# A change to a kernel

A Trainium2 kernel in Tile for eight cores. Each change is traced through the code before it is run; then its result is given, and at the end why.

## The inputs

From the reference program:

~~~python
D_MODEL = 1024
BATCH = 1
SEQ = 1024
DEPTH = 1
CHUNK = 64
Q_BLOCK = 128
HEAD_DIM = 64
SB_HEADS = D_MODEL // 256
SB_WIDTH = SB_HEADS * HEAD_DIM
RET_HEADS = D_MODEL // 128
RET_WIDTH = RET_HEADS * HEAD_DIM
CONV_WIDTH = D_MODEL - SB_WIDTH - RET_WIDTH
CONV_KERNEL = 31
D_FF = 4 * D_MODEL
EPS = 1e-6
ROPE_BASE = 10000.0
IN_COLS = 3 * SB_WIDTH + 4 * RET_WIDTH + 2 * CONV_WIDTH
kernel_name = "hybrid_sb_retention_conformer_block"
_first_inputs = setup_float32
_narrow_inputs = setup_float32
_drawn_inputs = setup_float32
def setup_float32(seed: int = 0) -> dict:
    key = jax.random.key(0)
    ks = jax.random.split(key, 16)
    f32 = jnp.float32
    nrm = lambda k, shape, s: jax.random.normal(k, shape, f32) * s
    return {
        "x": nrm(ks[0], (BATCH, SEQ, D_MODEL), 1.0),
        "mix_norm_g": 1.0 + nrm(ks[1], (DEPTH, D_MODEL), 0.02),
        "w_in": nrm(ks[2], (DEPTH, D_MODEL, IN_COLS), D_MODEL ** -0.5),
        "sb_q_norm_g": 1.0 + nrm(ks[3], (DEPTH, HEAD_DIM), 0.02),
        "sb_k_norm_g": 1.0 + nrm(ks[4], (DEPTH, HEAD_DIM), 0.02),
        "ret_norm_g": 1.0 + nrm(ks[5], (DEPTH, RET_WIDTH), 0.02),
        "conv_pw_b": nrm(ks[6], (DEPTH, 2 * CONV_WIDTH), 0.02),
        "conv_dw_w": nrm(ks[7], (DEPTH, CONV_KERNEL, CONV_WIDTH), CONV_KERNEL ** -0.5),
        "conv_dw_b": nrm(ks[8], (DEPTH, CONV_WIDTH), 0.02),
        "conv_ln_g": 1.0 + nrm(ks[9], (DEPTH, CONV_WIDTH), 0.02),
        "conv_ln_b": nrm(ks[10], (DEPTH, CONV_WIDTH), 0.02),
        "w_out": nrm(ks[11], (DEPTH, D_MODEL, D_MODEL), D_MODEL ** -0.5),
        "mlp_norm_g": 1.0 + nrm(ks[12], (DEPTH, D_MODEL), 0.02),
        "w_ff1": nrm(ks[13], (DEPTH, D_MODEL, D_FF), D_MODEL ** -0.5),
        "w_ff2": nrm(ks[14], (DEPTH, D_FF, D_MODEL), D_FF ** -0.5),
    }
def setup_float32(seed=0):
    import zlib
    import numpy as np
    out = dict(_first_inputs(seed))
    spreads = {}
    factors = {'mix_norm_g': 2.794,
     'sb_q_norm_g': 34.904,
     'sb_k_norm_g': 43.478,
     'ret_norm_g': 18.833,
     'conv_pw_b': 8.0,
     'conv_dw_b': 15.591,
     'conv_ln_g': 64.0,
     'conv_ln_b': 64.0,
     'mlp_norm_g': 10.447}
    for name, (base, spread) in spreads.items():
        noise = np.random.default_rng([zlib.crc32(name.encode()), seed]).standard_normal(out[name].shape)
        drawn = base * np.exp(spread * noise) if base else spread * noise
        out[name] = __import__('jax').numpy.asarray(drawn.astype(out[name].dtype))
    for name, factor in factors.items():
        out[name] = (out[name] * factor).astype(out[name].dtype)
    return out
def setup_float32(seed=0):
    out = dict(_narrow_inputs(seed))
    wider = {'sb_q_norm_g': 10.31,
     'sb_k_norm_g': 11.25,
     'ret_norm_g': 3.67,
     'conv_ln_g': 4.12,
     'conv_ln_b': 4.04}
    for name, times in wider.items():
        mean = out[name].mean()
        out[name] = (mean + times * (out[name] - mean)).astype(out[name].dtype)
    return out
def setup_float32(seed=0):
    import zlib
    import numpy as np
    out = dict(_drawn_inputs(seed))
    spreads = {}
    factors = {}
    for name, (base, spread) in spreads.items():
        noise = np.random.default_rng([zlib.crc32(name.encode()), seed]).standard_normal(out[name].shape)
        drawn = base * np.exp(spread * noise) if base else spread * noise
        out[name] = __import__('jax').numpy.asarray(drawn.astype(out[name].dtype))
    for name, factor in factors.items():
        out[name] = (out[name] * factor).astype(out[name].dtype)
    return out
def setup_inputs():
    return {k: jnp.asarray(v).astype(jnp.bfloat16) for k, v in setup_float32(0).items()}
~~~

## The kernel

This version passes the check below. Lines that stand in the diff are not repeated here, as marked.

~~~python
from contextlib import ExitStack
import numpy as np
import ml_dtypes
from concourse import bass, mybir
BF = mybir.dt.bfloat16
F32 = mybir.dt.float32
# ... lines 7 to 13 stand in the diff
def _tables():
    bf = ml_dtypes.bfloat16
    T = 1024
    p = np.arange(64)
    inv = 1.0 / (10000.0 ** np.linspace(0.0, 1.0, 32))
    ang = np.arange(T)[None, :] * inv[p // 2][:, None]
    scale = np.concatenate([np.ones(64), np.full(64, 0.125)])[:, None]
    rot_c = np.concatenate([np.cos(ang)] * 2) * scale
    rot_s = np.concatenate([np.sin(ang)] * 2) * scale
    rot = np.stack([rot_c, rot_s], axis=1)
    ident = np.eye(128)
    perm = np.zeros((128, 128))
    for i in range(64):
        perm[2 * i + 1, 2 * i] = -1.0
        perm[2 * i, 2 * i + 1] = 1.0
    i = np.arange(128)
    tri = (i[:, None] > i[None, :]).astype(float)
    ones = np.ones((128, 128))
    mean64 = np.zeros((128, 128))
    mean64[:64, :64] = 1.0 / 64
    mean64[64:, 64:] = 1.0 / 64
    mats = np.stack([ident, perm, tri, ones, mean64, ones / 1024.0, ones / 256.0], axis=1)
    diag = (i[:, None] < i[None, :]).astype(float)
    m0 = np.stack([diag, np.zeros((128, 128))], axis=1)
    m1 = np.stack([np.ones((128, 128)), diag], axis=1)
    masks = np.stack([m0, m1] * 4)
    dec = np.zeros((8, 128, 2, 128))
    sc = np.zeros((8, 128, 4), np.float32)
    for h in range(8):
        lg = np.log(1.0 - 2.0 ** (-5.0 - h))
        rel = i[None, :] - i[:, None]
        dec[h, :, 0] = np.where(rel >= 0, np.exp(lg * np.maximum(rel, 0)), 0.0)
        dec[h, :, 1] = np.exp(lg * (i + 1.0))[None, :]
# ... lines 47 to 53 stand in the diff
    x = ins["x"][0]
    w_in = ins["w_in"][0]
    w_out = ins["w_out"][0]
# ... lines 57 to 118 stand in the diff
            SP.dma_start(out=wo_h[:, :, two, :], in_=w_out[0:256, :].rearrange("(h p) d -> p h d", p=64))
        SP.dma_start(out=wo[:, 8:10, :], in_=w_out[768:1024, :].rearrange("(s p) d -> p s d", p=128))
# ... lines 121 to 263 stand in the diff
                cs = slice((4 * h + c) * 128, (4 * h + c) * 128 + 128)
                PE.matmul(m[:, c * 128 : c * 128 + 128], lhsT=rk[:, cs], rhs=rq[:, cs], start=True, stop=True)
            V.tensor_tensor(
# ... lines 267 to 313 stand in the diff
            s0 = (j // 2) * 128
            t = bank()
            PE.matmul(t[:, s0:512], lhsT=tri, rhs=sp[j][:, s0:512], start=True, stop=True)
            if S is not None:
# ... lines 318 to 324 stand in the diff
            if j:
# ... lines 326 to 405 stand in the diff
                d = 4 * g + q
                o = m[:, q * 128 : q * 128 + 128]
                for n, s in enumerate((8, 9, 0, 1, 2, 3, 4, 5, 6, 7)):
                    r = ycv[:, s - 8, :] if s >= 8 else every[:, s, :]
# ... lines 410 to 450 stand in the diff
            fin = fin_all[:, 8 * c0 : 8 * c1].rearrange("p (r f) -> p r f", r=8)
            with tc.collective(replica_groups=GROUP, shared_outs=[fin], sems=1) as cc:
                (recv,) = cc.sems
                inc = cc.remote_dma_broadcast_einops(fin, yo[:, c0:c1], remote_sem=recv, repeat="R p f -> S p R f")
                cc.wait_inc(recv, inc, acquire=[fin])
            SP.dma_start(out=out_v[:, :, c0:c1], in_=fin)
~~~

## The check

Each version is built for the chip and then run in the instruction-level simulator with its race detector on. The run must end, and the outputs must be finite and agree with the reference within bounds. A version can fail by a data race, a semaphore race, a deadlock, NaN or inf, wrong values, a read of memory that it has not written, or a refusal by the build. The simulator fills memory that was never written with NaN and refuses most reads of bytes that still belong to an earlier tile. Tile gives a tile its slot at its first write; tiles of one tag take their slots in the order in which the code first writes them, while other ready work may be reordered; a deadlock over slots is found when the kernel is built.

## Change 1, to the kernel above

~~~diff
--- before.py
+++ after.py
@@ -7,7 +7,6 @@
 AF = mybir.ActivationFunctionType
 OP = mybir.AluOpType
 GROUP = [list(range(8))]
-PAD = 32
 EPS = 1e-6
 def input_shard_spec():
     return {}
@@ -47,7 +46,14 @@
         sc[h, :, 0] = np.exp(lg * (127.0 - i))
         sc[h, :, 1] = np.exp(lg * 128.0)
         sc[h, :, 2] = 0.0 if h == 0 else 1.0
-    return rot.astype(bf), mats.astype(bf), masks.astype(bf), dec.astype(bf), sc
+    lo, hi = np.float32(EPS).astype(bf), None
+    hi = (np.float32(EPS) - lo.astype(np.float32)).astype(bf)
+    epsm = np.zeros((128, 2, 128))
+    epsm[:, 0, :] = lo.astype(np.float64) / 1024.0
+    epsm[:, 1, :] = hi.astype(np.float64) / 1024.0
+    mats = np.concatenate([mats, epsm], axis=1)
+    core = np.concatenate([masks, dec], axis=2)
+    return rot.astype(bf), mats.astype(bf), core.astype(bf), sc
 def kernel(tc, ins, outs):
     nc = tc.nc
     V, A, G, PE, SP = nc.vector, nc.scalar, nc.gpsimd, nc.tensor, nc.sync
@@ -57,62 +63,79 @@
     w_ff1 = ins["w_ff1"][0]
     w_ff2 = ins["w_ff2"][0]
     out = outs[0][0]
-    rot_d, mats_d, masks_d, dec_d, sc_d = [
-        nc.inline_tensor(t, name=n)
-        for t, n in zip(_tables(), ("t_rot", "t_mats", "t_masks", "t_dec", "t_sc"))
+    rot_d, mats_d, core_d, sc_d = [
+        nc.inline_tensor(t, name=n) for t, n in zip(_tables(), ("t_rot", "t_mats", "t_core", "t_sc"))
     ]
     pid = nc.partition_id()
     par = pid % 2
     hid = pid // 2
+    prev = (pid + 7) % 8
+    HI = slice(64, 128)
+    LO = slice(0, 64)
     with ExitStack() as stack:
-        pp = stack.enter_context(tc.psum_pool(name="ps", bufs=8))
-        late = stack.enter_context(tc.sbuf_pool(name="keep", bufs=1))
-        early = ExitStack()
-        sb = early.enter_context(tc.sbuf_pool(name="early", bufs=1))
+        pp = stack.enter_context(tc.psum_pool(name="ps", bufs=1))
+        sb = stack.enter_context(tc.sbuf_pool(name="keep", bufs=1))
         def bank(dtype=F32):
-            return pp.tile([128, 512 if dtype == F32 else 1024], dtype, tag="bank", name="bank")
+            return pp.tile([128, 512 if dtype == F32 else 1024], dtype, tag="bank", name="bank", bufs=6)
+        def acc():
+            return pp.tile([128, 512], F32, tag="acc", name="acc", bufs=2)
+        def tile(name, shape, dtype=BF, **kw):
+            return sb.tile(shape, dtype, name=name, **kw)
+        def slot(tag, name, shape, dtype=BF):
+            return sb.tile(shape, dtype, tag=tag, name=name)
+        class Arena:
+            def __init__(self, tag):
+                self.t, self.n = slot(tag, "a_" + tag, [128, 4096]), 0
+            def take(self, shape, dtype=BF):
+                n = int(np.prod(shape[1:])) * (2 if dtype == F32 else 1)
+                ap = self.t[0 : shape[0], self.n : self.n + n]
+                self.n += n
+                assert self.n <= 4096
+                if dtype == F32:
+                    ap = ap.bitcast(F32)
+                if len(shape) == 3:
+                    ap = ap.rearrange("p (a b) -> p a b", a=shape[1])
+                return ap
+        m1, m2, m3, m4, m5, m6, m7 = [Arena(t) for t in ("s_w24", "s_w25", "s_w26", "s_w27", "s_f", "s_y", "s_w12")]
+        w_src = w_in.rearrange("(k p) c -> p k c", p=128)
+        wr_src = w_in[:, 768:2816].rearrange("(k p) (c r e) -> p k c r e", p=128, c=4, e=64)
+        ws_src = w_in[:, 0:768].rearrange("(k p) (c r e) -> p k c r e", p=128, c=3, e=64)
+        xT = slot("s_x", "xT", [128, 8, 1024])
+        wg = slot("s_w", "wg", [128, 8, 8, 64])
+        vga = tile("vga", [16, 128])
+        vec = tile("vec", [128, 128])
+        mats = tile("mats", [128, 9, 128])
+        G.dma_start(out=mats[:], in_=mats_d[:])
+        G.dma_start(out=vga[0:8, :], in_=ins["mix_norm_g"][0].rearrange("(k p) -> k p", p=128))
+        G.dma_start(out=vga[8:16, :], in_=ins["mlp_norm_g"][0].rearrange("(k p) -> k p", p=128))
+        for k in range(8):
+            SP.dma_start(out=wg[:, k, 0:4, :], in_=wr_src[:, k, :, bass.ds(pid, 1), :].squeeze(2))
+            A.dma_start(out=wg[:, k, 4:6, :], in_=ws_src[:, k, 1:3, bass.ds(hid, 1), :].squeeze(2))
+            if k in (0, 1, 2, 4):
+                ks = slice(k, (1, 2, 4, 4, 8)[k])
+                A.dma_start(out=wg[:, ks, 6, :], in_=ws_src[:, ks, 0, bass.ds(hid, 1), :].squeeze(2))
+            SP.dma_start(out=xT[:, k, :], in_=x[:, k * 128 : (k + 1) * 128], transpose=True)
+        V.memset(vec[64:128, :], 0.0)
+        G.dma_start(out=vec[0:62, :], in_=ins["conv_dw_w"][0].rearrange("t (k p) -> (t k) p", p=128))
+        G.dma_start(out=vec[96:100, :], in_=ins["conv_pw_b"][0].rearrange("(k p) -> k p", p=128))
+        G.dma_start(out=vec[100:102, :], in_=ins["conv_dw_b"][0].rearrange("(k p) -> k p", p=128))
+        G.dma_start(out=vec[102:104, :], in_=ins["conv_ln_g"][0].rearrange("(k p) -> k p", p=128))
+        G.dma_start(out=vec[104:106, :], in_=ins["conv_ln_b"][0].rearrange("(k p) -> k p", p=128))
+        G.dma_start(out=vec[106:107, 64:128], in_=ins["sb_q_norm_g"][:])
+        G.dma_start(out=vec[107:108, 64:128], in_=ins["sb_k_norm_g"][:])
+        G.dma_start(out=vec[108:109, 0:64], in_=ins["ret_norm_g"][:, bass.ds(pid * 64, 64)])
+        core = tile("core", [128, 4, 128])
+        A.dma_start(out=core[:], in_=core_d[bass.ds(pid, 1)][0])
+        sc = tile("sc", [128, 4], F32)
+        A.dma_start(out=sc[:], in_=sc_d[bass.ds(pid, 1)][0])
         A.preload_act_table_set("natural_log_exp_and_others")
-        w_raw = sb.tile([128, 8, 448], BF, name="w_raw")
-        w_src = w_in.rearrange("(k p) c -> p k c", p=128)
-        cols = (
-            (0, 768, pid), (64, 1280, pid), (128, 2304, pid), (192, 256, hid),
-            (256, 1792, pid), (320, 512, hid), (384, 0, hid),
-        )
-        xT = sb.tile([128, 8, PAD + 1024], BF, name="xT")
-        V.memset(xT[:, :, 0:PAD], 0.0)
-        vec = sb.tile([91, 128], BF, name="vec")
-        V.memset(vec[64:91, :], 0.0)
-        mats = late.tile([128, 7, 128], BF, name="mats")
-        for half in range(2):
-            for o, base, idx in cols:
-                A.dma_start(
-                    out=w_raw[:, 4 * half : 4 * half + 4, o : o + 64],
-                    in_=w_src[:, 4 * half : 4 * half + 4, bass.ds(base + idx * 64, 64)],
-                )
-        G.dma_start(out=mats[:], in_=mats_d[:])
-        for n, (key, rows) in enumerate((("mix_norm_g", 0), ("mlp_norm_g", 8))):
-            G.dma_start(out=vec[rows : rows + 8, :], in_=ins[key][0].rearrange("(k p) -> k p", p=128))
-        G.dma_start(out=vec[16:20, :], in_=ins["conv_pw_b"][0].rearrange("(k p) -> k p", p=128))
-        G.dma_start(out=vec[20:22, :], in_=ins["conv_dw_b"][0].rearrange("(k p) -> k p", p=128))
-        G.dma_start(out=vec[22:24, :], in_=ins["conv_ln_g"][0].rearrange("(k p) -> k p", p=128))
-        G.dma_start(out=vec[24:26, :], in_=ins["conv_ln_b"][0].rearrange("(k p) -> k p", p=128))
-        G.dma_start(out=vec[26:88, :], in_=ins["conv_dw_w"][0].rearrange("t (k p) -> (t k) p", p=128))
-        G.dma_start(out=vec[88:89, 64:128], in_=ins["sb_q_norm_g"][:])
-        G.dma_start(out=vec[89:90, 64:128], in_=ins["sb_k_norm_g"][:])
-        G.dma_start(out=vec[90:91, 0:64], in_=ins["ret_norm_g"][:, bass.ds(pid * 64, 64)])
-        for k in range(8):
-            SP.dma_start(out=xT[:, k, PAD:], in_=x[:, k * 128 : (k + 1) * 128], transpose=True)
-        rot = sb.tile([128, 2, 1024], BF, name="rot")
-        G.dma_start(out=rot[:], in_=rot_d[:])
-        masks = sb.tile([128, 2, 128], BF, name="masks")
-        G.dma_start(out=masks[:], in_=masks_d[bass.ds(pid, 1)][0])
-        dec = sb.tile([128, 2, 128], BF, name="dec")
-        G.dma_start(out=dec[:], in_=dec_d[bass.ds(pid, 1)][0])
-        sc = late.tile([128, 4], F32, name="sc")
-        G.dma_start(out=sc[:], in_=sc_d[bass.ds(pid, 1)][0])
-        w_cv = late.tile([128, 8, 512], BF, name="w_cv")
+        w_cv = slot("s_cv", "w_cv", [128, 8, 512])
         SP.dma_start(out=w_cv[:], in_=w_src[:, :, 2816:3328])
-        wo = late.tile([128, 10, 1024], BF, name="wo")
+        rot = m7.take([128, 2, 1024])
+        SP.dma_start(out=rot[:], in_=rot_d[:])
+        masks, dec = core[:, 0:2, :], core[:, 2:4, :]
+        ident, perm, tri, ones, mean64, mean1024, mean256, eps_hi, eps_lo = [mats[:, n, :] for n in range(9)]
+        wo = tile("wo", [128, 10, 1024])
         SP.dma_start(out=wo[0:64, 0:8, :], in_=w_out[256:768, :].rearrange("(s p) d -> p s d", p=64))
         wo_h = wo[64:128, 0:8, :].rearrange("p (h two) d -> p h two d", two=2)
         for two in range(2):
@@ -121,143 +144,168 @@
         w1_src = w_ff1.rearrange("(k p) f -> p k f", p=128)
         w2_src = w_ff2.rearrange("(k p) d -> p k d", p=128)
         w1 = []
-        def load_w1(pool, c):
-            w1.append(pool.tile([128, 8, 512], BF, name=f"w1_{c}"))
-            SP.dma_start(out=w1[c][:], in_=w1_src[:, :, c * 512 : (c + 1) * 512])
-        for c in range(4):
-            load_w1(late, c)
-        ident, perm, tri, ones, mean64, mean1024, mean256 = [mats[:, n, :] for n in range(7)]
+        for c in range(2):
+            w1.append(tile(f"w1_{c}", [128, 8, 512])[:])
+            SP.dma_start(out=w1[c], in_=w1_src[:, :, c * 512 : (c + 1) * 512])
+        eps = tile("eps", [128, 1], F32)
+        V.memset(eps[:], EPS)
         vps = bank(BF)
-        PE.transpose(vps[:, 0:91], vec[0:91, :], ident[0:91, 0:91])
-        cv = sb.tile([128, 91], F32, name="cv")
-        V.tensor_copy(cv[:], vps[:, 0:91])
-        eps = late.tile([128, 1], F32, name="eps")
-        V.memset(eps[:], EPS)
-        mix_g, mlp_g = cv[:, 0:8], cv[:, 8:16]
-        gq = late.tile([128, 4], F32, name="gq")
-        V.tensor_scalar(gq[:, 0:1], cv[:, 88:89], 0.125, None, op0=OP.mult)
-        V.tensor_scalar(gq[:, 1:3], cv[:, 18:20], -1.0, None, op0=OP.mult)
-        V.tensor_scalar(gq[:, 3:4], cv[:, 90:91], 0.5, None, op0=OP.mult)
-        wg = w_raw
-        for k in range(8):
-            V.tensor_scalar(wg[:, k, :], w_raw[:, k, :], mix_g[:, k : k + 1], None, op0=OP.mult)
-        sq = sb.tile([128, 1, 1024], BF, name="sq")
-        for k in range(8):
-            if k == 0:
-                V.tensor_tensor(sq[:, 0, :], xT[:, k, PAD:], xT[:, k, PAD:], OP.mult)
-            else:
-                sqk = sb.tile([128, 1024], BF, name="sqk", bufs=2)
-                V.tensor_tensor(sqk[:], xT[:, k, PAD:], xT[:, k, PAD:], OP.mult)
-                V.tensor_tensor(sq[:, 0, :], sq[:, 0, :], sqk[:], OP.add)
-        x_blk = xT[:, :, PAD:].rearrange("p k (s a t) -> p k s a t", a=2, t=128)
-        xq = []
-        for k in range(8):
-            xq.append(sb.tile([128, 512], BF, name="xq", bufs=4))
-            V.tensor_copy(
-                xq[k][:].rearrange("p (s a t) -> p s a t", a=1, t=128), x_blk[:, k, :, bass.ds(par, 1), :]
-            )
+        PE.transpose(vps[:, 0:16], vga[:, :], ident[0:16, 0:16])
+        gv = tile("gv", [128, 16], F32)
+        V.tensor_copy(gv[:], vps[:, 0:16])
+        mix_g, mlp_g = gv[:, 0:8], gv[:, 8:16]
+        x_blk = xT[:].rearrange("p k (s a t) -> p k s a t", a=2, t=128)
+        xq = slot("s_xq", "xq", [128, 8, 512])
+        sqs = m3.take([128, 1024])
+        sqks = [m3.take([128, 1024]) for _ in range(2)]
+        p_v = [acc(), acc()]
         p_rqk = [bank(), bank()]
         p_gk = [bank(), bank()]
         p_q = bank()
-        p_v = [bank(), bank()]
-        def proj_k(k):
+        for k in range(8):
+            V.tensor_scalar(wg[:, k, 0:7, :], wg[:, k, 0:7, :], mix_g[:, k : k + 1], None, op0=OP.mult)
+            V.tensor_copy(
+                xq[:, k, :].rearrange("p (s a t) -> p s a t", a=1, t=128), x_blk[:, k, :, bass.ds(par, 1), :]
+            )
+            if k == 0:
+                A.activation(sqs[:], xT[:, 0, :], AF.Square)
+            else:
+                sqk = sqks[k % 2]
+                A.activation(sqk[:], xT[:, k, :], AF.Square)
+                V.tensor_tensor(sqs[:], sqs[:], sqk[:], OP.add)
             for h in range(2):
-                xs = xT[:, k, PAD + 512 * h : PAD + 512 * h + 512]
-                PE.matmul(p_gk[h][:], lhsT=wg[:, k, 128:256], rhs=xs, start=k == 0, stop=k == 7)
-            PE.matmul(p_q[64:128, :], lhsT=wg[:, k, 384:448], rhs=xq[k][:], start=k == 0, stop=k == 7)
+                xs = xT[:, k, 512 * h : 512 * h + 512]
+                PE.matmul(p_gk[h][:], lhsT=wg[:, k, 3:5, :], rhs=xs, start=k == 0, stop=k == 7)
+            PE.matmul(p_q[HI, :], lhsT=wg[:, k, 6, :], rhs=xq[:, k, :], start=k == 0, stop=k == 7)
             for h in range(2):
-                xs = xT[:, k, PAD + 512 * h : PAD + 512 * h + 512]
-                PE.matmul(p_rqk[h][:], lhsT=wg[:, k, 0:128], rhs=xs, start=k == 0, stop=k == 7)
+                xs = xT[:, k, 512 * h : 512 * h + 512]
+                PE.matmul(p_rqk[h][:], lhsT=wg[:, k, 0:2, :], rhs=xs, start=k == 0, stop=k == 7)
             for b in range(8):
                 PE.matmul(
                     p_v[b // 4][:, (b % 4) * 128 : (b % 4) * 128 + 128],
-                    lhsT=xT[:, k, PAD + b * 128 : PAD + b * 128 + 128],
-                    rhs=wg[:, k, 256:384],
+                    lhsT=xT[:, k, b * 128 : b * 128 + 128],
+                    rhs=wg[:, k, 2:6:3, :],
                     start=(k == 0 and b % 4 == 0),
                     stop=True,
                     skip_group_check=True,
                 )
-        for k in range(8):
-            proj_k(k)
-        rs = sb.tile([128, PAD + 1024], F32, name="rs")
-        V.memset(rs[:, 0:PAD], 1.0)
+        vpb = bank(BF)
+        PE.transpose(vpb[:, 0:128], vec[:, :], ident)
+        cv = tile("cv", [128, 128], F32)
+        V.tensor_copy(cv[:], vpb[:, 0:128])
+        cdw, pw_b, dw_b, ln_g, ln_b = cv[:, 0:62], cv[:, 96:100], cv[:, 100:102], cv[:, 102:104], cv[:, 104:106]
+        sbq_g, sbk_g, ret_g = cv[HI, 106:107], cv[HI, 107:108], cv[LO, 108:109]
+        npg = tile("npg", [128, 2], F32)
+        V.tensor_scalar(npg[:], pw_b[:, 2:4], -1.0, None, op0=OP.mult)
+        V.tensor_scalar(sbq_g, sbq_g, 0.125, None, op0=OP.mult)
+        diag = [slot(f"s_dg{c}", f"diag{c}", [128, 31, 128]) for c in range(2)]
+        cdw_v = cdw.rearrange("p (t c) -> p t c", c=2)
+        for c in range(2):
+            G.tensor_tensor(
+                diag[c][:], ident.unsqueeze(1).broadcast_to([128, 31, 128]),
+                cdw_v[:, :, c : c + 1].broadcast_to([128, 31, 128]), OP.mult,
+            )
+        rs = m1.take([128, 1024], F32)
+        sqq = m5.take([128, 512])
+        V.tensor_copy(
+            sqq[:].rearrange("p (s a t) -> p s a t", a=1, t=128),
+            sqs[:].rearrange("p (s a t) -> p s a t", a=2, t=128)[:, :, bass.ds(par, 1), :],
+        )
         for h in range(2):
             ms = bank()
-            PE.matmul(ms[:], lhsT=mean1024, rhs=sq[:, 0, 512 * h : 512 * h + 512], start=True, stop=True)
-            lt = sb.tile([128, 512], F32, name="lt", bufs=2)
+            PE.matmul(ms[:], lhsT=mean1024, rhs=sqs[:, 512 * h : 512 * h + 512], start=True, stop=True)
+            lt = tile("lt", [128, 512], F32, bufs=2)
             A.activation(lt[:], ms[:], AF.Ln, bias=eps[:])
-            A.activation(rs[:, PAD + 512 * h : PAD + 512 * h + 512], lt[:], AF.Exp, scale=-0.5)
+            A.activation(rs[:, 512 * h : 512 * h + 512], lt[:], AF.Exp, scale=-0.5)
         msn = bank()
         for b in range(8):
-            PE.matmul(msn[:, b : b + 1], lhsT=sq[:, 0, b * 128 : b * 128 + 128], rhs=mean1024[:, 0:1], start=b == 0, stop=True, skip_group_check=True)
-        rsn = sb.tile([128, 8], F32, name="rsn")
+            PE.matmul(msn[:, b : b + 1], lhsT=sqs[:, b * 128 : b * 128 + 128], rhs=mean1024[:, 0:1], start=b == 0, stop=True, skip_group_check=True)
+        rsn = tile("rsn", [128, 8], F32)
         A.activation(rsn[:], msn[:, 0:8], AF.Ln, bias=eps[:])
         A.activation(rsn[:], rsn[:], AF.Exp, scale=-0.5)
-        rs_blk = rs[:, PAD:].rearrange("p (s a t) -> p s a t", a=2, t=128)
-        HI = slice(64, 128)
-        LO = slice(0, 64)
-        qk0 = sb.tile([128, 1536], BF, name="qk0")
-        for h in range(2):
-            V.tensor_tensor(qk0[HI, 512 * h : 512 * h + 512], p_gk[h][HI, :], rs[HI, PAD + 512 * h : PAD + 512 * h + 512], OP.mult)
-        V.tensor_tensor(
-            qk0[HI, 1024:1536].rearrange("p (s a t) -> p s a t", a=1, t=128),
-            p_q[HI, :].rearrange("p (s a t) -> p s a t", a=1, t=128),
-            rs_blk[HI, :, bass.ds(par, 1), :],
-            OP.mult,
-        )
-        qk2 = sb.tile([128, 1536], BF, name="qk2")
-        V.tensor_tensor(qk2[HI, :], qk0[HI, :], qk0[HI, :], OP.mult)
-        qk_n = sb.tile([128, 1536], BF, name="qk_n")
+        e2 = tile("e2", [128, 1], F32)
+        V.memset(e2[:], EPS * EPS)
+        qk2 = m2.take([128, 1536])
+        qk_n = m2.take([128, 1536])
+        srcs = [p_gk[0], p_gk[1], p_q]
         for c in range(3):
-            m = bank()
-            rinv = sb.tile([128, 512], F32, name="rinv", bufs=2)
+            A.activation(qk2[HI, 512 * c : 512 * c + 512], srcs[c][HI, :], AF.Square)
+        for c in range(3):
+            m = bank()
             cs = slice(512 * c, 512 * c + 512)
-            PE.matmul(m[HI, :], lhsT=mean64[HI, HI], rhs=qk2[HI, cs], start=True, stop=True)
-            lt = sb.tile([128, 512], F32, name="lt", bufs=2)
-            A.activation(lt[HI, :], m[HI, :], AF.Ln, bias=eps[HI, :])
+            sx = sqs[:, cs] if c < 2 else sqq[:]
+            PE.matmul(m[HI, :], lhsT=eps_hi[:, 0:64], rhs=sx, start=True, stop=False)
+            PE.matmul(m[HI, :], lhsT=eps_lo[:, 0:64], rhs=sx, start=False, stop=False)
+            PE.matmul(m[HI, :], lhsT=mean64[HI, HI], rhs=qk2[HI, cs], start=False, stop=True)
+            lt = tile("lt", [128, 512], F32, bufs=2)
+            rinv = tile("rinv", [128, 512], F32, bufs=2)
+            A.activation(lt[HI, :], m[HI, :], AF.Ln, bias=e2[HI, :])
             A.activation(rinv[HI, :], lt[HI, :], AF.Exp, scale=-0.5)
-            gsc = cv[HI, 89:90] if c < 2 else gq[HI, 0:1]
-            V.scalar_tensor_tensor(qk_n[HI, cs], qk0[HI, cs], gsc, rinv[HI, :], op0=OP.mult, op1=OP.mult)
+            gsc = sbk_g if c < 2 else sbq_g
+            V.scalar_tensor_tensor(qk_n[HI, cs], srcs[c][HI, :], gsc, rinv[HI, :], op0=OP.mult, op1=OP.mult)
         kn = qk_n[HI, 0:1024]
         qn = qk_n[HI, 1024:1536]
-        v = sb.tile([128, 8, 128], BF, name="v")
+        rqk = m7.take([128, 1024])
+        for h in range(2):
+            V.tensor_tensor(rqk[:, 512 * h : 512 * h + 512], p_rqk[h][:], rs[:, 512 * h : 512 * h + 512], OP.mult)
+        rg = m2.take([64, 1024])
+        for h in range(2):
+            V.tensor_tensor(rg[:, 512 * h : 512 * h + 512], p_gk[h][LO, :], rs[LO, 512 * h : 512 * h + 512], OP.mult)
+        v = m3.take([128, 8, 128])
         for b in range(8):
             V.tensor_scalar(v[:, b, :], p_v[b // 4][:, (b % 4) * 128 : (b % 4) * 128 + 128], rsn[:, b : b + 1], None, op0=OP.mult)
-        sp, nl = [None] * 8, [None] * 8
+        xc = m5.take([128, 8, 160])
+        V.tensor_copy(xc[:, :, 32:160], xT[:, :, bass.ds(pid * 128, 128)])
+        V.tensor_copy(xc[:, :, 0:32], xT[:, :, bass.ds(prev * 128 + 96, 32)])
+        rsc = tile("rsc", [128, 160], F32)
+        V.tensor_copy(rsc[:, 32:160], rs[:, bass.ds(pid * 128, 128)])
+        V.tensor_copy(rsc[:, 0:32], rs[:, bass.ds(prev * 128 + 96, 32)])
+        xo = tile("xo", [128, 8, 128])
+        G.tensor_copy(xo[:], xc[:, :, 32:160])
+        xcg = m5.take([128, 8, 160])
+        V.tensor_tensor(xcg[:], xc[:], mix_g.unsqueeze(2).broadcast_to([128, 8, 160]), OP.mult)
+        sp_all = slot("s_w22", "sp_all", [128, 8, 512])
+        nl_all = slot("s_w23", "nl_all", [128, 8, 512])
+        sp = [sp_all[:, j, :] for j in range(8)]
+        nl = [nl_all[:, j, :] for j in range(8)]
         for j in range(7, -1, -1):
             s0 = (j // 2) * 128
             z = bank()
             PE.matmul(z[:, s0:512], lhsT=kn[:, j * 128 : j * 128 + 128], rhs=qn[:, s0:512], start=True, stop=True)
-            sp[j] = sb.tile([128, 512], BF, name=f"sp{j}")
-            nl[j] = sb.tile([128, 512], BF, name=f"nl{j}")
             A.activation(sp[j][:, s0:512], z[:, s0:512], AF.Softplus)
             A.activation(nl[j][:, s0:512], z[:, s0:512], AF.Softplus, scale=-1.0)
-            V.tensor_tensor(sp[j][:, s0 : s0 + 128], sp[j][:, s0 : s0 + 128], masks[:, j % 2, :], OP.mult)
-        rg = sb.tile([64, 1024], BF, name="rg")
-        for h in range(2):
-            V.tensor_tensor(rg[:, 512 * h : 512 * h + 512], p_gk[h][LO, :], rs[LO, PAD + 512 * h : PAD + 512 * h + 512], OP.mult)
-        rgp = sb.tile([64, 1024], F32, name="rgp")
+            G.tensor_tensor(sp[j][:, s0 : s0 + 128], sp[j][:, s0 : s0 + 128], masks[:, j % 2, :], OP.mult)
+        rgp = m1.take([64, 1024], F32)
         A.activation(rgp[:], rg[:], AF.Softplus, scale=-1.0)
-        rqk = sb.tile([128, 1024], BF, name="rqk")
-        for h in range(2):
-            V.tensor_tensor(rqk[:, 512 * h : 512 * h + 512], p_rqk[h][:], rs[:, PAD + 512 * h : PAD + 512 * h + 512], OP.mult)
-        rt1 = sb.tile([128, 1024], BF, name="rt1")
-        G.tensor_tensor(rt1[:], rqk[:], rot[:, 0, :], OP.mult)
-        rt2 = sb.tile([128, 1024], BF, name="rt2")
+        pa, pg = bank(), bank()
+        for dst, off in ((pg, 256), (pa, 0)):
+            for c in range(2):
+                for k in range(8):
+                    PE.matmul(dst[:, 160 * c : 160 * c + 160], lhsT=w_cv[:, k, off + c * 128 : off + c * 128 + 128], rhs=xcg[:, k, :], start=k == 0, stop=k == 7)
+        gcv = tile("gcv", [128, 2, 160], F32)
+        acv = tile("acv", [128, 2, 160], F32)
+        rsc_b = rsc[:].unsqueeze(1).broadcast_to([128, 2, 160])
+        V.tensor_tensor(gcv[:], pg[:, 0:320].rearrange("p (c t) -> p c t", c=2), rsc_b, OP.mult)
+        for c in range(2):
+            A.activation(gcv[:, c, :], gcv[:, c, :], AF.Softplus, scale=-1.0, bias=npg[:, c : c + 1])
+        V.tensor_tensor(acv[:], pa[:, 0:320].rearrange("p (c t) -> p c t", c=2), rsc_b, OP.mult)
+        rt1 = m7.take([128, 1024])
+        V.tensor_tensor(rt1[:], rqk[:], rot[:, 0, :], OP.mult)
+        rt2 = tile("rt2", [128, 1024])
         for h in range(2):
             m = bank()
             PE.matmul(m[:], lhsT=perm, rhs=rqk[:, 512 * h : 512 * h + 512], start=True, stop=True)
             V.tensor_tensor(rt2[:, 512 * h : 512 * h + 512], m[:], rot[:, 1, 512 * h : 512 * h + 512], OP.mult)
-        rq = sb.tile([64, 1024], BF, name="rq")
-        rk = sb.tile([64, 1024], BF, name="rk")
+        rq = m4.take([64, 1024])
+        rk = m4.take([64, 1024])
+        V.tensor_tensor(rk[:], rt1[HI, :], rt2[HI, :], OP.add)
         V.tensor_tensor(rq[:], rt1[LO, :], rt2[LO, :], OP.add)
-        V.tensor_tensor(rk[:], rt1[HI, :], rt2[HI, :], OP.add)
-        qd = sb.tile([64, 1024], BF, name="qd")
-        V.tensor_tensor(
-            qd[:].rearrange("p (c t) -> p c t", c=8), rq[:].rearrange("p (c t) -> p c t", c=8),
-            dec[LO, 1:2, :].broadcast_to([64, 8, 128]), OP.mult,
-        )
-        aT = sb.tile([128, 8, 128], BF, name="aT")
+        mk = bank(BF)
+        for c in range(8):
+            PE.transpose(mk[:, c * 64 : c * 64 + 64], rk[:, c * 128 : c * 128 + 128], ident[LO, LO])
+        kd = m5.take([128, 8, 64])
+        V.tensor_scalar(kd[:].rearrange("p c d -> p (c d)"), mk[:, 0:512], sc[:, 0:1], None, op0=OP.mult)
+        aT = m4.take([128, 8, 128])
         for h in range(2):
             m = bank()
             for c in range(4):
@@ -267,47 +315,36 @@
                 aT[:, 4 * h : 4 * h + 4, :], m[:].rearrange("p (c t) -> p c t", c=4),
                 dec[:, 0:1, :].broadcast_to([128, 4, 128]), OP.mult,
             )
-        mk = bank(BF)
-        for c in range(8):
-            PE.transpose(mk[:, c * 64 : c * 64 + 64], rk[:, c * 128 : c * 128 + 128], ident[LO, LO])
-        kd = sb.tile([128, 8, 64], BF, name="kd")
-        V.tensor_scalar(kd[:].rearrange("p c d -> p (c d)"), mk[:, 0:512], sc[:, 0:1], None, op0=OP.mult)
+        qd = m4.take([64, 1024])
+        V.tensor_tensor(
+            qd[:].rearrange("p (c t) -> p c t", c=8), rq[:].rearrange("p (c t) -> p c t", c=8),
+            dec[LO, 1:2, :].broadcast_to([64, 8, 128]), OP.mult,
+        )
         mkv = bank()
         for c in range(7):
             PE.matmul(mkv[LO, c * 64 : c * 64 + 64], lhsT=kd[:, c, :], rhs=v[:, c, 0:64], start=True, stop=True)
-        st = sb.tile([64, 8, 64], BF, name="st")
-        stf = [None] + [sb.tile([64, 64], F32, name=f"stf{c}") for c in range(1, 8)]
+        st = m5.take([64, 8, 64])
+        stf = [None] + [tile(f"stf{c}", [64, 64], F32) for c in range(1, 8)]
         V.tensor_copy(stf[1][:], mkv[LO, 0:64])
         for c in range(2, 8):
             V.scalar_tensor_tensor(stf[c][:], stf[c - 1][:], sc[LO, 1:2], mkv[LO, (c - 1) * 64 : c * 64], op0=OP.mult, op1=OP.add)
         for c in range(1, 8):
             G.tensor_copy(st[:, c, :], stf[c][:])
-        snd = late.tile([128, 8, 128], BF, name="snd")
-        V.memset(snd[HI, :, :], 0.0)
-        ro2 = sb.tile([64, 1024], BF, name="ro2")
-        rgt = sb.tile([64, 1024], BF, name="rgt")
-        rgs = sb.tile([64, 1024], BF, name="rgs")
-        mo = [bank(), bank()]
-        for h in range(2):
-            rri = sb.tile([64, 512], F32, name="rri")
-            yr = sb.tile([64, 512], F32, name="yr")
-            hs = slice(512 * h, 512 * h + 512)
+        snd = tile("snd", [128, 8, 128])
+        G.memset(snd[HI, :, :], 0.0)
+        mo = [acc(), acc()]
+        for h in range(2):
             for c in range(4):
                 cc = 4 * h + c
                 o = mo[h][LO, c * 128 : c * 128 + 128]
                 PE.matmul(o, lhsT=v[:, cc, 0:64], rhs=aT[:, cc, :], start=True, stop=cc == 0)
                 if cc:
                     PE.matmul(o, lhsT=st[:, cc, :], rhs=qd[:, cc * 128 : cc * 128 + 128], start=False, stop=True)
-            A.activation(ro2[:, hs], mo[h][LO, :], AF.Square)
-            m = bank()
-            PE.matmul(m[LO, :], lhsT=mean64[LO, LO], rhs=ro2[:, hs], start=True, stop=True)
-            lt = sb.tile([128, 512], F32, name="lt", bufs=2)
-            A.activation(lt[LO, :], m[LO, :], AF.Ln, bias=eps[LO, :])
-            A.activation(rri[:], lt[LO, :], AF.Exp, scale=-0.5)
-            A.activation(rgt[:, hs], rgp[:, hs], AF.Exp, scale=-1.0)
-            V.tensor_tensor(rgs[:, hs], rgt[:, hs], rg[:, hs], OP.mult)
-            V.scalar_tensor_tensor(yr[:], mo[h][LO, :], cv[LO, 90:91], rri[:], op0=OP.mult, op1=OP.mult)
-            V.tensor_tensor(snd[LO, 4 * h : 4 * h + 4, :].rearrange("p b t -> p (b t)"), yr[:], rgs[:, hs], OP.mult)
+        hcv = tile("hcv", [128, 2, 160])
+        A.activation(gcv[:], gcv[:], AF.Exp, scale=-1.0)
+        for c in range(2):
+            V.scalar_tensor_tensor(hcv[:, c, :], acv[:, c, :], pw_b[:, c : c + 1], gcv[:, c, :], op0=OP.add, op1=OP.mult)
+        V.tensor_scalar(hcv[:, :, 0:32], hcv[:, :, 0:32], sc[:, 2:3], None, op0=OP.mult)
         S = None
         po = bank()
         for j in range(7, -1, -1):
@@ -318,7 +355,7 @@
                 s1 = ((j + 1) // 2) * 128
                 PE.matmul(t[:, s1:512], lhsT=ones, rhs=S[:, s1:512], start=False, stop=True, skip_group_check=True)
             PE.matmul(t[:, s0:512], lhsT=ident, rhs=nl[j][:, s0:512], start=False, stop=True, skip_group_check=True)
-            wt = sb.tile([128, 512], BF, name="wt", bufs=3)
+            wt = tile("wt", [128, 512], bufs=3)
             A.activation(wt[:, s0:512], t[:, s0:512], AF.Exp, scale=-1.0)
             V.tensor_tensor(wt[:, s0 : s0 + 128], wt[:, s0 : s0 + 128], masks[:, j % 2, :], OP.mult)
             PE.matmul(po[HI, s0:512], lhsT=v[:, j, 64:128], rhs=wt[:, s0:512], start=j == 7, stop=True, skip_group_check=True)
@@ -326,80 +363,71 @@
                 if S is None:
                     S = sp[j]
                 else:
-                    S2 = sb.tile([128, 512], BF, name="S", bufs=3)
+                    S2 = tile("S", [128, 512], bufs=3)
                     s1 = ((j + 1) // 2) * 128
                     if s1 > s0:
                         V.tensor_copy(S2[:, s0:s1], sp[j][:, s0:s1])
                     V.tensor_tensor(S2[:, s1:512], S[:, s1:512], sp[j][:, s1:512], OP.add)
                     S = S2
+        ro2 = m6.take([64, 1024])
+        rgt = m6.take([64, 1024])
+        rgs = m6.take([64, 1024])
+        for h in range(2):
+            rri = tile("rri", [64, 512], F32)
+            yr = tile("yr", [64, 512], F32)
+            hs = slice(512 * h, 512 * h + 512)
+            A.activation(ro2[:, hs], mo[h][LO, :], AF.Square)
+            m = bank()
+            PE.matmul(m[LO, :], lhsT=mean64[LO, LO], rhs=ro2[:, hs], start=True, stop=True)
+            lt = tile("lt", [128, 512], F32, bufs=2)
+            A.activation(lt[LO, :], m[LO, :], AF.Ln, bias=eps[LO, :])
+            A.activation(rri[:], lt[LO, :], AF.Exp, scale=-0.5)
+            A.activation(rgt[:, hs], rgp[:, hs], AF.Exp, scale=-1.0)
+            V.tensor_tensor(rgs[:, hs], rgt[:, hs], rg[:, hs], OP.mult)
+            V.scalar_tensor_tensor(yr[:], mo[h][LO, :], ret_g, rri[:], op0=OP.mult, op1=OP.mult)
+            V.tensor_tensor(snd[LO, 4 * h : 4 * h + 4, :].rearrange("p b t -> p (b t)"), yr[:], rgs[:, hs], OP.mult)
         V.tensor_copy(
             snd[HI, :, :].rearrange("p (s a) t -> p s a t", a=2)[:, :, bass.ds(par, 1), :],
             po[HI, :].rearrange("p (s a t) -> p s a t", a=1, t=128),
         )
-        xc = sb.tile([128, 8, 160], BF, name="xc")
-        G.tensor_copy(xc[:], xT[:, :, bass.ds(pid * 128, 160)])
-        rsc = sb.tile([128, 160], F32, name="rsc")
-        G.tensor_copy(rsc[:], rs[:, bass.ds(pid * 128, 160)])
-        wcg = w_cv
-        for k in range(8):
-            V.tensor_scalar(wcg[:, k, :], w_cv[:, k, :], mix_g[:, k : k + 1], None, op0=OP.mult)
-        hcv = sb.tile([128, 2, 160], F32, name="hcv")
-        acv = sb.tile([128, 2, 160], F32, name="acv")
-        for c in range(2):
-            pa, pg = bank(), bank()
-            for dst, off in ((pa, 0), (pg, 256)):
-                for k in range(8):
-                    PE.matmul(dst[:, 0:160], lhsT=wcg[:, k, off + c * 128 : off + c * 128 + 128], rhs=xc[:, k, :], start=k == 0, stop=k == 7)
-            V.tensor_tensor(acv[:, c, :], pa[:, 0:160], rsc[:], OP.mult)
-            V.tensor_tensor(hcv[:, c, :], pg[:, 0:160], rsc[:], OP.mult)
-            V.tensor_scalar(hcv[:, c, :], hcv[:, c, :], cv[:, 18 + c : 19 + c], -80.0, op0=OP.add, op1=OP.max)
-            A.activation(hcv[:, c, :], hcv[:, c, :], AF.Exp, scale=-1.0)
-            V.tensor_scalar(hcv[:, c, :], hcv[:, c, :], 1.0, None, op0=OP.add)
-            V.reciprocal(hcv[:, c, :], hcv[:, c, :])
-            V.scalar_tensor_tensor(hcv[:, c, :], acv[:, c, :], cv[:, 16 + c : 17 + c], hcv[:, c, :], op0=OP.add, op1=OP.mult)
-            V.tensor_scalar(hcv[:, c, 0:PAD], hcv[:, c, 0:PAD], sc[:, 2:3], None, op0=OP.mult)
-        cacc = sb.tile([128, 2, 128], F32, name="cacc")
-        for c in range(2):
-            V.tensor_scalar(cacc[:, c, :], hcv[:, c, 2 : 130], cv[:, 26 + c : 27 + c], cv[:, 20 + c : 21 + c], op0=OP.mult, op1=OP.add)
-            for tap in range(1, 31):
-                V.scalar_tensor_tensor(
-                    cacc[:, c, :], hcv[:, c, 2 + tap : 130 + tap], cv[:, 26 + 2 * tap + c : 27 + 2 * tap + c], cacc[:, c, :],
-                    op0=OP.mult, op1=OP.add,
-                )
-        c16 = sb.tile([128, 2, 128], BF, name="c16")
-        V.tensor_copy(c16[:], cacc[:])
-        mm = bank()
-        for c in range(2):
-            PE.matmul(mm[:, 0:128], lhsT=mean256, rhs=c16[:, c, :], start=c == 0, stop=c == 1)
-        for c in range(2):
-            V.tensor_tensor(cacc[:, c, :], cacc[:, c, :], mm[:, 0:128], OP.subtract)
-        V.tensor_tensor(c16[:], cacc[:], cacc[:], OP.mult)
-        mv = bank()
-        for c in range(2):
-            PE.matmul(mv[:, 0:128], lhsT=mean256, rhs=c16[:, c, :], start=c == 0, stop=c == 1)
-        crs = sb.tile([128, 128], F32, name="crs")
-        A.activation(crs[:], mv[:, 0:128], AF.Ln, bias=eps[:])
-        A.activation(crs[:], crs[:], AF.Exp, scale=-0.5)
-        ycv = late.tile([128, 2, 128], BF, name="ycv")
-        cth = sb.tile([128, 2, 128], F32, name="cth")
-        for c in range(2):
-            V.tensor_tensor(cacc[:, c, :], cacc[:, c, :], crs[:], OP.mult)
-            V.tensor_scalar(cacc[:, c, :], cacc[:, c, :], cv[:, 22 + c : 23 + c], cv[:, 24 + c : 25 + c], op0=OP.mult, op1=OP.add)
-            V.tensor_scalar(cth[:, c, :], cacc[:, c, :], -80.0, None, op0=OP.max)
-            A.activation(cth[:, c, :], cth[:, c, :], AF.Exp, scale=-1.0)
-            V.tensor_scalar(cth[:, c, :], cth[:, c, :], 1.0, None, op0=OP.add)
-            V.reciprocal(cth[:, c, :], cth[:, c, :])
-            V.tensor_tensor(ycv[:, c, :], cacc[:, c, :], cth[:, c, :], OP.mult)
-        every = late.tile([128, 8, 128], BF, name="every")
-        G.tensor_copy(every[:, 0, 0:8], xT[:, :, PAD])
+        every = tile("every", [128, 8, 128])
+        G.tensor_copy(every[:, 0, 0:8], xT[:, :, 0])
         with tc.collective(replica_groups=GROUP, shared_outs=[every[:]], sems=1) as cc:
             (recv,) = cc.sems
             inc = cc.remote_dma_broadcast_einops(every[:], snd[:], remote_sem=recv, rearrange="R P S F -> S P R F")
+            cps = bank()
+            for c in range(2):
+                for tap in range(31):
+                    PE.matmul(cps[:, c * 128 : c * 128 + 128], lhsT=diag[c][:, tap, :], rhs=hcv[:, c, 2 + tap : 130 + tap], start=tap == 0, stop=tap == 30)
+            cacc = tile("cacc", [128, 2, 128], F32)
+            c16 = tile("c16", [128, 2, 128])
+            for c in range(2):
+                V.tensor_scalar(cacc[:, c, :], cps[:, c * 128 : c * 128 + 128], dw_b[:, c : c + 1], None, op0=OP.add)
+            V.tensor_copy(c16[:], cacc[:])
+            mm = bank()
+            for c in range(2):
+                PE.matmul(mm[:, 0:128], lhsT=mean256, rhs=c16[:, c, :], start=c == 0, stop=c == 1)
+            V.tensor_tensor(cacc[:], cacc[:], mm[:, 0:128].unsqueeze(1).broadcast_to([128, 2, 128]), OP.subtract)
+            V.tensor_tensor(c16[:], cacc[:], cacc[:], OP.mult)
+            mv = bank()
+            for c in range(2):
+                PE.matmul(mv[:, 0:128], lhsT=mean256, rhs=c16[:, c, :], start=c == 0, stop=c == 1)
+            crs = tile("crs", [128, 128], F32)
+            A.activation(crs[:], mv[:, 0:128], AF.Ln, bias=eps[:])
+            A.activation(crs[:], crs[:], AF.Exp, scale=-0.5)
+            ycv = tile("ycv", [128, 2, 128])
+            cth = tile("cth", [128, 2, 128], F32)
+            V.tensor_tensor(cacc[:], cacc[:], crs[:].unsqueeze(1).broadcast_to([128, 2, 128]), OP.mult)
+            for c in range(2):
+                V.tensor_scalar(cacc[:, c, :], cacc[:, c, :], ln_g[:, c : c + 1], ln_b[:, c : c + 1], op0=OP.mult, op1=OP.add)
+            V.tensor_scalar(cth[:], cacc[:], -80.0, None, op0=OP.max)
+            A.activation(cth[:], cth[:], AF.Exp, scale=-1.0)
+            A.activation(cth[:], cth[:], AF.Ln, bias=1.0)
+            A.activation(cth[:], cth[:], AF.Exp, scale=-1.0)
+            V.tensor_tensor(ycv[:], cacc[:], cth[:], OP.mult)
             cc.wait_inc(recv, inc, acquire=[every[:]])
-        xo = late.tile([128, 8, 128], BF, name="xo")
-        G.tensor_copy(xo[:], xT[:, :, bass.ds(pid * 128 + PAD, 128)])
-        x2T = late.tile([128, 8, 128], BF, name="x2T")
-        hT = late.tile([128, 8, 128], BF, name="hT")
+        x2T = tile("x2T", [128, 8, 128])
+        hT = tile("hT", [128, 8, 128])
         for g in range(2):
             m = bank()
             for q in range(4):
@@ -410,41 +438,45 @@
                     PE.matmul(o, lhsT=wo[:, s, d * 128 : d * 128 + 128], rhs=r, start=n == 0, stop=n == 9)
                 V.tensor_tensor(x2T[:, d, :], o, xo[:, d, :], OP.add)
                 V.tensor_scalar(hT[:, d, :], x2T[:, d, :], mlp_g[:, d : d + 1], None, op0=OP.mult)
-        early.close()
-        sb = stack.enter_context(tc.sbuf_pool(name="ffn", bufs=1, reuse_waits="tile"))
-        for c in (4, 5, 6, 7):
-            load_w1(sb, c)
+        def load1(t, c0, c1):
+            SP.dma_start(out=t, in_=w1_src[:, :, c0 * 512 : c1 * 512])
+        w1.append(slot("s_w12", "w1_2", [128, 8, 512])[:])
+        load1(w1[2], 2, 3)
+        w1xt = slot("s_x", "w1_x", [128, 8, 1024])
+        load1(w1xt[:], 3, 5)
+        w1 += [w1xt[:, :, 0:512], w1xt[:, :, 512:1024]]
+        for tag, c in (("s_w", 5), ("s_xq", 6), ("s_cv", 7)):
+            w1.append(slot(tag, f"w1_{c}", [128, 8, 512])[:])
+            load1(w1[c], c, c + 1)
         w2 = []
         for c in range(8):
-            w2.append(sb.tile([128, 4, 1024], BF, name=f"w2_{c}"))
+            w2.append(slot(f"s_w2{c}" if c > 1 else f"s_dg{c}", f"w2_{c}", [128, 4, 1024]))
             SP.dma_start(out=w2[c][:], in_=w2_src[:, 4 * c : 4 * c + 4, :])
-        fT = late.tile([128, 32, 128], BF, name="fT")
+        fT = slot("s_f", "fT", [128, 32, 128])
         for f4 in range(8):
             m = bank()
             for q in range(4):
-                f = 4 * f4 + q
                 for k in range(8):
                     PE.matmul(m[:, q * 128 : q * 128 + 128], lhsT=w1[f4][:, k, q * 128 : q * 128 + 128], rhs=hT[:, k, :], start=k == 0, stop=k == 7)
-            fr = sb.tile([128, 512], F32, name="fr", bufs=2)
+            fr = tile("lt", [128, 512], F32, bufs=2)
             A.activation(fr[:], m[:], AF.Relu)
             V.scalar_tensor_tensor(fT[:, 4 * f4 : 4 * f4 + 4, :].rearrange("p a b -> p (a b)"), m[:], 0.0, fr[:], op0=OP.max, op1=OP.mult)
         mx = bank(BF)
         for d in range(8):
             PE.transpose(mx[:, d * 128 : d * 128 + 128], x2T[:, d, :], ident)
-        x2n = sb.tile([128, 1024], BF, name="x2n")
+        ybuf = slot("s_y", "ybuf", [128, 4, 1024])
+        x2n, junk, yo = ybuf[:, 0, :], ybuf[:, 1, :], ybuf[:, 2, :]
         V.tensor_copy(x2n[:], mx[:])
-        junk = sb.tile([128, 1024], BF, name="junk")
-        ss = sb.tile([128, 2], F32, name="ss")
+        ss = tile("ss", [128, 2], F32)
         A.activation(junk[:], x2n[:], AF.Square, accum_out=ss[:, 0:1])
         V.tensor_scalar(ss[:, 1:2], ss[:, 0:1], 1.0 / 1024.0, EPS, op0=OP.mult, op1=OP.add)
-        r2 = sb.tile([128, 1], F32, name="r2")
+        r2 = tile("r2", [128, 1], F32)
         V.reciprocal(r2[:], ss[:, 1:2])
-        yo = sb.tile([128, 1024], BF, name="yo")
         out_v = out.rearrange("(r p) d -> p r d", p=128)
-        fin_all = sb.tile([128, 8192], BF, name="fin_all")
+        fin_all = slot("s_x", "fin_all", [128, 8192])
         bounds = [0, 512, 768, 1024]
         for c0, c1 in zip(bounds[:-1], bounds[1:]):
-            m = bank()
+            m = acc()
             for f in range(32):
                 PE.matmul(m[:, 0 : c1 - c0], lhsT=fT[:, f, :], rhs=w2[f // 4][:, f % 4, c0:c1], start=f == 0, stop=f == 31)
             V.scalar_tensor_tensor(yo[:, c0:c1], m[:, 0 : c1 - c0], r2[:], x2n[:, c0:c1], op0=OP.mult, op1=OP.add)
~~~

### Trace

1. Hunks in order.
 - `PAD` is deleted.
 - `_tables` appends two eps matrices (mats has 9) and joins masks and dec into `core`.
 - The pools become one SBUF pool and one PSUM pool, with tag `bank` bufs=6 and tag `acc` bufs=2. Seven `Arena` tiles are cut by `take`.
 - `vga` and `vec` replace the one 91-row `vec`; `wg` gets per-k loads.
 - Projections move into one loop; the q/k norm folds eps into the matmul; the conv input gets a wrapped 32-column halo.
 - The conv becomes 31 matmuls for each `c` against `diag`, inside the first collective.
 - FFN weights and `fin_all` reuse slots by tag.

2. Tables. masks is (8,128,2,128) and dec is (8,128,2,128). Joined on axis 2 they give (8,128,4,128), which matches `core` [128,4,128]. The name list unpacks nine entries of mats. The shapes agree.

3. Arenas, limit 4096 bf16 elements.
 - m1: 2048+2048 = 4096.
 - m2: 1536+1536+1024 = 4096.
 - m3: 1024+2048+1024 = 4096.
 - m4: 4·1024 = 4096.
 - m5: 512+1280+1280+512+512 = 4096.
 - m6: 3072.
 - m7: 2048+1024+1024 = 4096.
 No assert fires.

4. SBUF bytes per partition.
 - Tag slots: s_x 16384, s_w 8192, s_cv 8192, s_w12 8192, s_xq 8192, two s_dg 16384, s_w22..27 49152, s_f and s_y 16384; sum 131072.
 - wo 20480, w1_0/1 16384; 167936.
 - vga, vec, mats, core, sc, eps, gv, cv, npg: 256+256+2304+1024+16+4+64+512+8 = 4444; 172380.
 - lt 4096, rinv 4096, rsn 32, e2 4, rsc 640, xo 2048, gcv and acv 2560, rt2 2048, stf 1792, snd 2048, hcv 640; 192384.
 - wt and S 6144, rri and yr 4096, every 2048, cacc to cth 3584, x2T and hT 4096, ss and r2 12; 212364.
 Rounding six small tiles up to 32 bytes adds 148, giving 212512. The Trainium skill's SBUF page leaves about 208 KiB. It fits by about 320 bytes.

5. `wg` loads. `wr_src[:, k, :, ds, :].squeeze(2)` gives [128,4,64] into columns 0:4: rq, rk, v, g. `ws_src` c=1:3 gives sb k and v in columns 4:6. Column 6 (q) is loaded at k=0 (0:1), k=1 (1:2), k=2 (2:4), k=4 (4:8), so each k has it before its scaling. Column 7 is unwritten; reads stop at `0:7`. `3:5` is g with sb k, and `2:6:3` is rv with sb v, the pairs the old columns held.

6. `vec`, row by row. `V.memset(vec[64:128, :], 0.0)` writes rows 64 to 127. `G.dma_start(out=vec[0:62, :], ...)` brings 31·2 = 62 rows, 0 to 61. The remaining DMAs write rows 96–99, 100–101, 102–103, 104–105, 106, 107 and 108, all inside the memset. Which line writes rows 62 and 63? None does. `vec` has its own tag in a fresh pool.

7. Is that hole read? `PE.transpose(vpb[:, 0:128], vec[:, :], ident)` takes all 128 rows, so partitions 62 and 63 go in while never written. In the old code the DMA rows 0:88 and the memset 64:91 covered everything read by `vec[0:91, :]`. In the simulator these rows hold NaN. If the transpose moves data, `vpb` columns 62 and 63 become NaN, and `V.tensor_copy(cv[:], vpb[:, 0:128])` copies them. The used slices `cv[:, 0:62]` and `96:109` avoid those columns. If it multiplies by the identity, NaN times 0 would spread to all of `cv`. Either way the PE instruction reads unwritten bytes, on every core and every schedule.

8. `vga`: two DMAs of 8 rows fill all 16, and the transpose reads 16. That one is covered.

9. PSUM slots. `vps`, p_gk, p_q and p_rqk fill six banks; p_v takes both acc slots. `vps` ends at the `gv` copy. Its slot can then serve vpb, ms, ms, msn and the three `m` in turn, each released by its copy or Ln before the next. The p_gk banks live until `rg`, after which `z` has room. `mo` waits for `p_v`, whose last read is `v`. No cycle.

10. q/k norm: p/√(mean p² + eps·mean x² + eps²) equals the old p·rs/√(rs²·mean p² + eps). `eps_hi` sums sqs·eps/1024 over 128 partitions; `e2` is eps². c=2 uses `sqq`, the par half. Values agree. `scalar_tensor_tensor` has one PSUM input.

11. Conv: `prev*128+96` for pid 0 is 992, ending at 1024, in bounds; sc column 2 zeroes it. `npg` negates the gate bias, and exp(−softplus(−g)) is the sigmoid. The last tap 30 reads 32:160. The `c` groups are finished before the next start, so the zero region clears only bits of a closed group. The clamped exp reaches e^80, and Ln then gives 80: finite.

12. Slot handover: wg, xq and w_cv end before w1_5 to w1_7; `xT` ends before `w1_x`, whose last matmul at f4=4 precedes `fin_all`; `diag` ends in the collective before w2_0. Each earlier tenant's accesses precede the next one's first write in the code, so no slot cycle forms. How the collective context treats the compute placed within it is not visible in the printed lines; the Trainium skill does not say.

13. Weighing: layout, capacity, banks and algebra hold. The one fault is rows 62 and 63 of `vec`, read by the second transpose with no writer. It is met early and on every schedule. The doubt is whether dead NaN columns would be tolerated. The forecast is a failure as a read of memory never written.

Verdict before the run: it reads memory that it has not written, or goes out of bounds (chance of passing: 24 in 100).

### Result

The version produced NaN or inf.

~~~text
concourse.bass_interp.WorkerFailure: Worker process crashed during simulation: 1 (exit code 1), 2 (exit code 1), 3 (exit code 1), 4 (exit code 1), 5 (exit code 1), 6 (exit code 1), 7 (exit code 1), 8 (exit code 1)
Worker 1 raised bass_rust.NonfiniteError: bank_325 has 256 nan elements, 1.5625%
(The other workers' errors are in this exception's `raised`, and on stderr.)
~~~

## Trying a fix

Steps 6 and 7 found it. The 256 nan elements of `bank_325` are 1.5625% of 128 × 128: `vpb` columns 62 and 63 on 128 partitions. The two rows need a finite writer; widening the existing memset supplies it and leaves all column indices alone.

~~~diff
--- before.py
+++ after.py
@@ -116,5 +116,5 @@
                 A.dma_start(out=wg[:, ks, 6, :], in_=ws_src[:, ks, 0, bass.ds(hid, 1), :].squeeze(2))
             SP.dma_start(out=xT[:, k, :], in_=x[:, k * 128 : (k + 1) * 128], transpose=True)
-        V.memset(vec[64:128, :], 0.0)
+        V.memset(vec[:, :], 0.0)
         G.dma_start(out=vec[0:62, :], in_=ins["conv_dw_w"][0].rearrange("t (k p) -> (t k) p", p=128))
         G.dma_start(out=vec[96:100, :], in_=ins["conv_pw_b"][0].rearrange("(k p) -> k p", p=128))
~~~

All 128 rows of `vec` are now written before the second transpose, so columns 62 and 63 come out zero. The memset starts at partition 0, takes no new space, and precedes the row DMAs in the code, so the load of rows 0 to 61 waits for it and keeps the last word. What remains is a second fault that the early stop hid: the slot handovers, the conv inside the collective or its bf16 rounding. The trace found none of these, so a pass is likely. Chance of passing: 86 in 100.

The patched version stopped with an error in the simulator.

~~~text
concourse.bass_interp.WorkerFailure: Worker process crashed during simulation: 1 (exit code 1), 2 (exit code 1), 3 (exit code 1), 4 (exit code 1), 5 (exit code 1), 6 (exit code 1), 7 (exit code 1), 8 (exit code 1)
Worker 1 raised AssertionError: Valid range for Ln on the Scalar Engine is [-1.8446744073709552e19, 1.8446744073709552e19], got 2.0818976e20
(The other workers' errors are in this exception's `raised`, and on stderr.)
~~~

### A second try, on top of the first

The first fault is gone; a second one that it hid now shows. The simulator's Ln takes inputs only up to 1.8446744073709552e19, which is 2^64, and got 2.0818976e20, about e^46.8. The line that can reach this is `A.activation(cth[:], cth[:], AF.Ln, bias=1.0)`. The change put it and the `Exp` after it in place of an add of 1.0 and a reciprocal, but kept the floor of -80.0, which lets the first `Exp` reach e^80. `ln_g`, near 64, brings `cacc` to about -46.8. Step 11 took e^80 to be harmless because it is finite. A repair that keeps the Ln has to keep the argument below 2^64, whose logarithm is 44.36. A floor of -40.0 does, at 2.4e17, and keeps the Ln and Exp form. The gate of `hcv` goes through Softplus and has no separate Ln.

~~~diff
--- before.py
+++ after.py
@@ -421,5 +421,5 @@
             for c in range(2):
                 V.tensor_scalar(cacc[:, c, :], cacc[:, c, :], ln_g[:, c : c + 1], ln_b[:, c : c + 1], op0=OP.mult, op1=OP.add)
-            V.tensor_scalar(cth[:], cacc[:], -80.0, None, op0=OP.max)
+            V.tensor_scalar(cth[:], cacc[:], -40.0, None, op0=OP.max)
             A.activation(cth[:], cth[:], AF.Exp, scale=-1.0)
             A.activation(cth[:], cth[:], AF.Ln, bias=1.0)
~~~

With the floor at -40.0 the Ln reads at most about 2.4e17, some eighty times below its limit. Below the floor the sigmoid becomes 4e-18 instead of something smaller, so even `cacc` in the hundreds gives a product near 1e-15, far under any bound. No space, slot or ordering changes. The other Ln inputs are means of squares of moderate size. Left over are later faults in the slot handovers or the bf16 conv, which neither run is known to have reached. Chance of passing: 86 in 100.

The patched version passed the check.

The pass confirms both hunks: the memset alone removed the NaN stop, and the floor on top removed the Ln stop. The patched version was not run on a chip. The patch cures both faults for the check and keeps the change whole. It gives up the overlap of the memset with the load of rows 0 to 61, and the sigmoid's exact tail below -40. The second try was wrong to count the conv among what no run had reached: the Ln that stopped the second run reads values computed from `cps`, so the conv matmuls had run by then. The comparison of the outputs was still to come.

## Why change 1 failed

The rule that decides the first fault is the check's refusal of NaN, here from its own NaN fill, and it is applied to what instructions read on the way, a PSUM tile included, not to the outputs alone. Before the change the DMAs into rows 0 to 87 and the memset of rows 64 to 90 left no gap in the 91 rows that the transpose took.

The second rule is the simulator's too: Ln on the Scalar Engine has a bounded range, far narrower than fp32's. Before the change `cth` went through an add of 1.0 and `V.reciprocal`, where e^80, about 5.5e34, is an ordinary fp32 number; the floor of -80.0 guarded fp32 overflow, not an Ln.

If a chip's transpose likewise only moves data, stale bytes would land in two columns of `cv` that no line uses.

On a chip. If the transpose only moves data there too, only the checker objects to the two unwritten rows (not run).

The trace in hindsight. The forecast was right about the first failure and its place, though it named an unwritten read and the check reported NaN. Steps 6 and 7 decided it, and they hold. The message settles the doubt of steps 7 and 13: NaN stayed in two columns instead of spreading to all of `cv`, and dead NaN columns that the copy reads are not tolerated. Recounted, step 3's arena sums and step 4's 212512 bytes hold. Step 11's "Ln then gives 80: finite" is wrong for the simulator: it asked whether the value is finite and not whether Ln accepts it. The first stop hid this until `vec` was mended. Step 13's "The one fault is rows 62 and 63" is wrong for the same reason: the input of the new Ln was a second fault. Step 12 left open how the collective treats the compute inside it; the patched version, which keeps that compute there, passed.

To carry over. When a packed table is laid out anew with gaps between its DMAs, list the rows each memset and DMA writes and compare them with the rows the transpose reads, unused ones included. When a function is swapped for another, check the old clamp against the new function's input range, not only against overflow.
